# Output chunk 0 of the middle macro-blocks moved entirely to the 32×32 transpose path, with the corner transpose split out on the tensor engine

A Trainium2 kernel in Tile, reviewed for correctness before it was run.

## The reference

~~~python
import numpy as np
def setup_inputs():
    return {
        "x": np.random.randn(8192, 8192).astype(np.float32),
        "k": 1,
    }
def reference(x: np.ndarray, k: int) -> np.ndarray:
    return np.rot90(x, k)
import numpy as _np_drawn
_drawn = setup_inputs
def setup_inputs():
    _np_drawn.random.seed(146725708)
    return _drawn()
~~~

## The kernel before

This version passed the check below.

~~~python
import copy
import concourse.bass as bass
import concourse.tile as tile
from concourse import mybir
P = 128
R = 1024
T = R // P
W = 4096
G = 4
J = W // (G * P)
CH = G * P
F = G * R
SLOTS = T * J - 1
Q = 32
BY_DVE = 3
BY_POOL = 7
LAST_DVE = 6
LAST_POOL = 6
LAST_PE = [0, 1, 3, 5, 7]
BY_PE = [0]
EARLY = range(T + 2)
BOTH = EARLY[-4:]
END = T
H = 2
BUFS = 5
LINE = 1024
OFTEN = 4
FIRST_BUF = [0, 1, 2, 3, 4, 0, 1, 2, 4]
LOAD_BUF = {1: 0, 3: 3, 5: 1, 7: 2}
BACK, AGAIN = 6, 3
LEAD = 8.5
HEAD = 224
def whole_reads(nc):
    for fn in nc.m.functions:
        for block in fn.blocks:
            for n, ins in enumerate(block.instructions):
                if not isinstance(ins, mybir.InstDMACopy):
                    continue
                src = ins.ins[0]
                ap = [list(d) for d in src.ap]
                if len(ap) == 3 and ap[2][0] == 1 and ap[1][0] == ap[2][1]:
                    ap = [ap[0], [1, 1], [1, ap[1][1] * ap[2][1]]]
                    block.instructions[n] = copy.replace(
                        ins,
                        ins=[copy.replace(src, ap=ap)],
                        ant_dge_precooked=False,
                    )
class Rows:
    def __init__(self, x, top, few, cols):
        self.x, self.top, self.few, self.cols = x, top, few, cols
    def at(self, shift):
        if isinstance(shift, int):
            return self.x[self.top + shift : self.top + shift + P, self.cols][self.few, :]
        return self.x[bass.ds(self.top + shift, P), self.cols]
    def key(self):
        return (str(self.few), str(self.cols))
def key_of(v):
    if isinstance(v, bass.AP):
        return (v.tensor.name, v.offset, str(list(v.ap)))
    if isinstance(v, Rows):
        return v.key()
    return str(v)
class Op:
    def __init__(self, name, args, kwargs):
        self.name, self.args, self.kwargs, self.inc = name, args, kwargs, None
    def then_inc(self, sem, n=1):
        assert self.inc is None
        self.inc = (sem, n)
    def key(self):
        if self.name == "wait_ge":
            return (self.name, str(self.args[0]))
        named = sorted((k, key_of(v)) for k, v in self.kwargs.items())
        return (self.name, [key_of(v) for v in self.args], named, str(self.inc))
    def run(self, e, shift=0, value=None):
        if self.name == "wait_ge":
            e.wait_ge(self.args[0], self.args[1] if value is None else value)
            return
        kwargs = {k: v.at(shift) if isinstance(v, Rows) else v for k, v in self.kwargs.items()}
        i = getattr(e, self.name)(*self.args, **kwargs)
        if self.inc:
            i.then_inc(*self.inc)
class Program:
    def __init__(self):
        self.parts, self.now = {}, None
    def part(self, kk):
        self.now = self.parts.setdefault(kk, [])
    def __getattr__(self, name):
        def record(*args, **kwargs):
            op = Op(name, args, kwargs)
            self.now.append(op)
            return op
        return record
    def play(self, nc, e, first=None, times=0):
        span = range(first, first + 2 * times) if times else range(0)
        for kk, ops in self.parts.items():
            if kk not in span:
                for op in ops:
                    op.run(e)
            elif kk == first:
                self.loop(nc, e, first, times)
    def loop(self, nc, e, first, times):
        turns = [
            [op for kk in (first + 2 * i, first + 2 * i + 1) for op in self.parts[kk]]
            for i in range(times)
        ]
        for i, ops in enumerate(turns):
            assert len(ops) == len(turns[0]), (str(e.engine), i, len(ops), len(turns[0]))
            for a, b in zip(ops, turns[0]):
                assert a.key() == b.key(), (str(e.engine), i, a.key(), b.key())
        with nc.Fori(1, times + 1, engines=[e.engine]) as i:
            passed = nc.alloc_semaphore("passed") if e is nc.gpsimd else None
            waited = False
            for ops in zip(*turns):
                op = ops[0]
                if waited and op.name != "wait_ge" and passed is not None:
                    e.sem_inc(passed, 1)
                waited = op.name == "wait_ge"
                if op.name == "wait_ge":
                    n = [o.args[1] for o in ops]
                    step = n[1] - n[0]
                    assert n == [n[0] + k * step for k in range(times)]
                    assert n[0] > 0 and step >= 0
                    op.run(e, value=i * step + (n[0] - step) if step else n[0])
                    continue
                left = [v.top for o in ops for v in o.kwargs.values() if isinstance(v, Rows)]
                if left:
                    step = left[1] - left[0]
                    assert left == [left[0] + k * step for k in range(times)]
                    op.run(e, shift=i * step - step)
                else:
                    op.run(e)
def slot(kk, t, j):
    return t * J + j if kk % 2 == 0 else j * J + t
def kernel_body(tc: tile.TileContext, x: bass.AP, k: bass.AP, out: bass.AP):
    nc = tc.nc
    assert k == 1, f"only k=1 supported, got {k}"
    nc.at_finalize(whole_reads)
    N, M = x.shape
    dt = x.dtype
    macros = [(r0, c0) for r0 in range(0, N, R) for c0 in range(0, M, W)]
    KK = len(macros)
    n_out = KK * J
    n_load = KK * T
    assert T == J
    outs = [(kk, range(T), [j]) for kk in range(KK - 1) for j in range(J)]
    wide = T // END
    for t in range(0, T, END):
        outs.append((KK - 1, range(t, t + END), range(wide)))
    outs += [(KK - 1, range(T), [j]) for j in range(wide, J)]
    assert len(outs) == n_out
    outs = [(*o, [(j, g * P) for j in reversed(o[2]) for g in range(G)]) for o in outs]
    def by_pe(kk):
        if kk == 0:
            return list(range(J))
        if kk == KK - 1:
            return LAST_PE
        return BY_PE if kk < KK - 2 else [*range(0, J, 2), J - 1]
    def mixed(kk, j):
        return j == 0 and 0 < kk < KK - 1
    def whole(kk, t):
        return [j for j in by_pe(kk) if t == T - 1 or not mixed(kk, j)]
    def in_quadrants(kk, t, j):
        return j not in whole(kk, t)
    both = [mixed(kk, js[0]) for kk, _, js, _ in outs]
    moved = [in_quadrants(kk, 0, js[0]) for kk, _, js, _ in outs]
    FIRST = [n_out - J, n_out - J + 1]
    parts, evicted, seen = {}, {}, 0
    for n, (kk, ts, js, blocks) in enumerate(outs):
        if moved[n] and not both[n]:
            continue
        rows = len(ts) * P
        end = len(blocks) * rows
        ends = [F // H, F - CH, F] if kk < KK - 1 else [F // H, end]
        if kk < KK - 1 and js[0] == J - 1:
            ends = [F // H, F // H + rows, F]
        spans = [range(lo, hi, P) for lo, hi in zip([0, *ends], ends)]
        halves = [(i + (kk == KK - 1)) % H for i in range(len(spans))]
        order = [seen + i for i in range(len(spans))]
        if n in FIRST:
            tiles = [range(T // 2), range(T // 2, T)]
            if n == FIRST[0]:
                tiles = [range(T // 2), range(T // 2, T - 1), [T - 1]]
            spans = [[g * rows + t * P for g in range(G) for t in few] for few in tiles]
            halves = [1, 0, 0][: len(spans)]
            order = [seen, seen + 1, seen + 3] if n == FIRST[0] else [seen - 1, seen + 1]
        elif both[n]:
            spans = [[g * rows + (T - 1) * P for g in range(G)]]
        elif kk < KK - 1 and js[0] == 0:
            tiles = [range(T // 2), range(T // 2, T - 1), [T - 1]]
            spans = [[g * rows + t * P for g in range(G) for t in few] for few in tiles]
        parts[n] = []
        for span, h, k in zip(spans, halves, order):
            cols = [
                f
                for f in span
                if kk == KK - 1 or js[0] < J - 1 or ts[f % rows // P] < T - 1
            ]
            parts[n].append((k, h, tuple(cols)))
            evicted[k] = seen
            seen += 1
    def moved_until(n):
        return sum(moved[: n + 1])
    def turned_until(n):
        return sum(len(parts[i]) for i in range(n + 1) if i in parts)
    head = nc.alloc_sbuf_tensor("head", [P, HEAD], dt)
    ident, scratch = head[:, :P], head[:, P : P + 1]
    bufs = [nc.alloc_sbuf_tensor(f"buf{i}", [P, F], dt) for i in range(BUFS)]
    ring = nc.alloc_sbuf_tensor("ring", [P, SLOTS * CH], dt)
    for b in bufs:
        assert nc.lookup_mloc(b).addr % LINE == 0
    psum = nc.alloc_psum_tensor("psum", [P, F], mybir.dt.float32)
    ps = [psum[:, h * F // H : (h + 1) * F // H] for h in range(H)]
    corner = ps[1][:, F // H - CH :]
    s_id = nc.alloc_semaphore("s_id")
    s_land = [nc.alloc_semaphore(f"s_land{i}") for i in range(BUFS)]
    s_store = [nc.alloc_semaphore(f"s_store{i}") for i in range(BUFS)]
    s_rev = nc.alloc_semaphore("s_rev")
    s_half = nc.alloc_semaphore("s_half")
    s_ev = nc.alloc_semaphore("s_ev")
    s_corner = nc.alloc_semaphore("s_corner")
    s_freed = nc.alloc_semaphore("s_freed")
    s_act = nc.alloc_semaphore("s_act")
    s_dve = nc.alloc_semaphore("s_dve")
    s_pool = nc.alloc_semaphore("s_pool")
    def load_buf(m):
        if m < len(FIRST_BUF):
            return FIRST_BUF[m]
        return LOAD_BUF.get(m % T, OFTEN)
    def out_buf(n):
        e = n - (n_out - J)
        if e < 0:
            return load_buf(n + BACK + T if n % 2 else n - AGAIN + BACK + T)
        ends = [load_buf(n_load - 2), load_buf(n_load - 5), load_buf(n_load - 1)]
        ends += [load_buf(n_load - 7), load_buf(n_load - 3)]
        return ends[e % len(ends)]
    def before(n, b):
        return (
            [i for i in range(n_out) if i < n and out_buf(i) == b],
            [m for m in range(n_load) if m - LEAD < n and load_buf(m) == b],
        )
    def once(e):
        seen = {}
        def wait(sem, n):
            if seen.get(sem, 0) < n:
                seen[sem] = n
                e.wait_ge(sem, n)
        return wait
    def room_for(wait, n):
        b = out_buf(n)
        stores, loads = before(n, b)
        if stores and (not loads or stores[-1] > loads[-1] - LEAD):
            wait(s_store[b], 16 * len(stores))
        elif loads:
            taken(wait, loads[-1])
    def taken(wait, m):
        kk, t = divmod(m, T)
        wait(s_rev, max(rev[m, j] for j in range(J)))
        if t == T - 1 and kk < KK - 1:
            wait(s_corner, kk + 1)
    def strides(js, unit):
        for n in range(len(js), 0, -1):
            if len(js) % n:
                continue
            step = js[1] - js[0] if n > 1 else 1
            jump = js[n] - js[0] if n < len(js) else 0
            if js == [js[0] + i * jump + k * step for i in range(len(js) // n) for k in range(n)]:
                return [[jump * unit, len(js) // n]] * (n < len(js)) + [[step * unit, n]]
    def split(js):
        while js:
            n = max(n for n in range(1, len(js) + 1) if strides(js[:n], 1))
            yield js[:n]
            js = js[n:]
    pieces, rev = {}, {}
    done = 0
    for m in range(n_load):
        kk, t = divmod(m, T)
        here = whole(kk, t)
        rest = [j for j in range(J) if j not in here]
        if kk == KK - 1:
            got = [here, rest] if t < T - 1 else [here[:1], here[1:-1], rest, here[-1:]]
        elif t < T - 1:
            got = [here, rest]
        else:
            inner = [j for j in here if 0 < j < J - 1]
            got = [here[:1], [j for j in rest if j < J - 1], [J - 1], inner]
        got = [part for js in got for part in split(js)]
        pieces[m] = got
        for js in got:
            done += 1
            for j in js:
                rev[m, j] = done
    def at(v, first, dims):
        return bass.AP(
            tensor=v.tensor, offset=v[:, first : first + 1].offset, ap=[v.ap[0], *dims]
        )
    def landed(b, js):
        return at(bufs[b][:], (js[0] + 1) * CH - 1, [*strides(js, CH), [-1, CH]])
    def chunk(kk, t, js):
        if (kk, t, js[0]) == (KK - 1, T - 1, J - 1):
            return at(ring[:], 0, [[CH, 1], [1, CH]])
        places = [slot(kk, t, j) for j in js]
        assert max(places) < SLOTS
        return at(ring[:], places[0] * CH, [*strides(places, CH), [1, CH]])
    def moves(n, share):
        kk, ts, (j,), _ = outs[n]
        rows = len(ts) * P
        ends = (0, J - 1) if both[n] else (J - 1,)
        places = [slot(kk, t, j) for t in ts if t < T - 1 or j not in ends]
        ((step, tiles),) = strides(places, CH)
        for a, q in share:
            yield (
                at(
                    bufs[out_buf(n)][q * Q : q * Q + Q, :],
                    a * Q,
                    [[rows, G], [P, tiles], [1, Q]],
                ),
                at(
                    ring[a * Q : a * Q + Q, :],
                    places[0] * CH + q * Q,
                    [[P, G], [step, tiles], [1, Q]],
                ),
            )
    pairs = [(a, q) for a in range(P // Q) for q in range(P // Q)]
    def shares(n):
        d, g = (BY_DVE, BY_POOL) if n < n_out - J else (LAST_DVE, LAST_POOL)
        return pairs[:d], pairs[d : d + g], pairs[d + g :]
    def load(e, m, queue):
        r0, c0 = macros[m // T]
        b = load_buf(m)
        rows = slice(0, P)
        if m in BOTH:
            rows = slice(0 if queue is nc.scalar else 1, P, 2)
        r = r0 + m % T * P
        e.dma_start(
            out=bufs[b][rows, :], in_=Rows(x, r, rows, slice(c0, c0 + W))
        ).then_inc(s_land[b], 16)
    def queues(m):
        if m in BOTH:
            return [nc.scalar, nc.sync]
        return [nc.sync if m in EARLY and m % 2 else nc.scalar]
    def load_in_turn(e, m, queue):
        if queue not in queues(m):
            return
        b = load_buf(m)
        stores, loads = before(m - LEAD, b)
        if stores and stores[-1] > loads[-1] - LEAD:
            e.wait_ge(s_store[b], 16 * len(stores))
        else:
            taken(e.wait_ge, loads[-1])
        load(e, m, queue)
    def landings(m):
        return 16 * sum(1 + (i in BOTH) for i in range(m + 1) if load_buf(i) == load_buf(m))
    def turned_in(n):
        kk, _, (j,), _ = outs[n]
        return rev[kk * T + T - 1 - (j == J - 1 or both[n]), j]
    with tc.tile_critical():
        for m in range(BUFS):
            for e in queues(m):
                program = Program()
                program.part(-1)
                load(program, m, e)
                program.play(nc, e)
    tc.close()
    tc.compile()
    def by_gpsimd(e):
        e.part(-1)
        e.memset(ident, 0.0).then_inc(s_id, 1)
        e.wait_ge(s_id, 1)
        e.affine_select(
            out=ident,
            in_=ident,
            compare_op=mybir.AluOpType.not_equal,
            fill=1.0,
            base=0,
            pattern=[[-1, P]],
            channel_multiplier=1,
        ).then_inc(s_id, 1)
        wait = once(e)
        for n, (kk, _, js, _) in enumerate(outs):
            e.part(kk)
            if moved[n]:
                room_for(wait, n)
                wait(s_rev, turned_in(n))
                share = shares(n)[1]
                for c, (to, of) in enumerate(moves(n, share)):
                    if c == len(share) - 1:
                        wait(s_act, moved_until(n))
                        wait(s_dve, moved_until(n))
                    i = e.tensor_copy(out=to, in_=of)
                i.then_inc(s_pool, 1)
    def by_sync(e):
        e.part(-1)
        wait = once(e)
        for m in EARLY[BUFS:]:
            load_in_turn(e, m, nc.sync)
        for n, (kk, ts, js, blocks) in enumerate(outs):
            r0, c0 = macros[kk]
            rows = len(ts) * P
            b = out_buf(n)
            if moved[n]:
                wait(s_pool, moved_until(n))
            if n in parts:
                wait(s_ev, turned_until(n))
            groups = len(blocks)
            top = M - c0 - js[0] * CH - groups * P
            left = r0 + ts[0] * P
            e.dma_start(
                out=out[top : top + groups * P, left : left + rows].rearrange(
                    "(g m) f -> m g f", m=P
                ),
                in_=bufs[b][:, : groups * rows].rearrange("m (g f) -> m g f", f=rows),
            ).then_inc(s_store[b], 16)
    def by_vector(e):
        wait = once(e)
        for m in range(n_load):
            kk, t = divmod(m, T)
            e.part(kk)
            b = load_buf(m)
            n = m - T
            if n >= 0 and moved[n]:
                room_for(wait, n)
                wait(s_rev, turned_in(n))
                for to, of in moves(n, shares(n)[0]):
                    i = e.tensor_copy(out=to, in_=of)
                i.then_inc(s_dve, 1)
            e.wait_ge(s_land[b], landings(m))
            if n >= 0:
                if moved[n]:
                    e.wait_ge(s_pool, moved_until(n))
                if n in parts:
                    e.wait_ge(s_half, turned_until(n))
            for js in pieces[m]:
                if (m, js[0]) == (n_load - 1, J - 1):
                    e.wait_ge(s_half, turned_until(KK * J - J))
                if kk < KK - 1 and (t, js[0]) == (T - 1, J - 1):
                    wait(s_rev, rev[m, 0])
                    e.tensor_copy(
                        out=at(bufs[b][:], 0, [[CH, 1], [1, CH]]), in_=landed(b, js)
                    ).then_inc(s_rev, 1)
                    continue
                turn = e.transpose if in_quadrants(kk, t, js[0]) else e.tensor_copy
                turn(out=chunk(kk, t, js), in_=landed(b, js)).then_inc(s_rev, 1)
        for n in range(n_out - J, n_out):
            if moved[n]:
                room_for(wait, n)
                wait(s_rev, turned_in(n))
                for to, of in moves(n, shares(n)[0]):
                    i = e.tensor_copy(out=to, in_=of)
                i.then_inc(s_dve, 1)
    def in_turn():
        for n in parts:
            if n == FIRST[0]:
                early, late = parts[n], parts[FIRST[1]]
                yield n, early[:2]
                yield FIRST[1], late[:1]
                yield n, early[2:]
                yield FIRST[1], late[1:]
            elif n != FIRST[1]:
                yield n, parts[n]
    def by_tensor(e):
        e.part(-1)
        wait = once(e)
        e.wait_ge(s_id, 2)
        used = {}
        for n, some in in_turn():
            kk, ts, js, blocks = outs[n]
            e.part(kk)
            rows = len(ts) * P
            order = [(part, f) for part in some for f in part[2]]
            if js[0] == 0 and kk < KK - 1:
                late = parts[n][-1]
                order.sort(key=lambda o: (o[0] == late, o[1] % rows, o[1]))
            last = dict(order)
            for part, f in order:
                _, h, cols = part
                j, off = blocks[f // rows]
                t = ts[f % rows // P]
                if kk < KK - 1 and js[0] == 0 and f == parts[n][-1][2][0]:
                    m = kk * T + T - 1
                    wait(s_rev, rev[m, J - 1])
                    wait(s_freed, kk)
                    for g in range(G):
                        i = e.transpose(
                            corner[:, g * P : g * P + P],
                            bufs[load_buf(m)][:, g * P : g * P + P],
                            ident,
                        )
                    i.then_inc(s_corner, 1)
                if n == KK * J - J and h:
                    wait(s_freed, KK - 1)
                if used.get(h, part) != part:
                    wait(s_ev, evicted[used[h][0]] + 1)
                wait(s_rev, rev[kk * T + t, j])
                if part == parts[n][0] and f == last[part] and n != FIRST[1] and not both[n]:
                    room_for(wait, n)
                to = cols.index(f) * P
                i = e.transpose(
                    ps[h][:, to : to + P],
                    chunk(kk, t, [j])[:, 0, off : off + P],
                    ident,
                )
                if f == last[part]:
                    i.then_inc(s_half, 1)
                    used[h] = part
    def load_behind(n):
        kk, _, js, _ = outs[n]
        if both[n]:
            return len(shares(n)[2])
        if not moved[n]:
            if kk == 0:
                return 1 if n == 1 else None
            return len(parts[n]) - 1 if js[0] == 0 else 0
        return 3 if js[0] > 1 and n - 1 in parts else None
    def by_scalar(e):
        e.part(-1)
        wait = once(e)
        e.wait_ge(s_id, 2)
        e.copy(scratch, ident[:, :1])
        for m in EARLY[BUFS:]:
            load_in_turn(e, m, nc.scalar)
        for n, (kk, ts, js, blocks) in enumerate(outs):
            e.part(kk)
            rows = len(ts) * P
            b = out_buf(n)
            copies = list(moves(n, shares(n)[2])) if moved[n] else []
            steps = copies + parts.get(n, [])
            due = load_behind(n)
            due = len(steps) if due is None else due
            for i, step in enumerate(steps):
                if i == due:
                    load_behind_output(e, n)
                if i == 0:
                    if moved[n] or n == FIRST[1] or (kk < KK - 1 and js[0] == J - 1):
                        room_for(wait, n)
                if kk < KK - 1 and js[0] == J - 1 and i == (1 if copies else 0):
                    e.wait_ge(s_corner, kk + 1)
                    e.copy(
                        at(bufs[b][:], rows - P, [[rows, G], [1, P]]),
                        at(corner, 0, [[P, G], [1, P]]),
                    ).then_inc(s_freed, 1)
                if i < len(copies):
                    to, of = step
                    op = e.copy(to, of)
                    if i == len(copies) - 1:
                        op.then_inc(s_act, 1)
                    continue
                k, h, cols = step
                e.wait_ge(s_half, k + 1)
                run, deep = len(cols) * P, 1
                if cols[-1] - cols[0] >= run:
                    run = P * sum(f // rows == cols[0] // rows for f in cols)
                    deep = len(cols) * P // run
                e.copy(
                    at(bufs[b][:], cols[0], [[rows, deep], [1, run]]),
                    at(ps[h], 0, [[run, deep], [1, run]]),
                ).then_inc(s_ev, 1)
            if due == len(steps):
                load_behind_output(e, n)
    def load_behind_output(e, n):
        m = n + T + 1
        if m not in EARLY and m < n_load:
            load_in_turn(e, m, nc.scalar)
    for e, by, first, times in (
        (nc.sync, by_sync, None, 0),
        (nc.gpsimd, by_gpsimd, 1, 6),
        (nc.vector, by_vector, 2, 6),
        (nc.tensor, by_tensor, 2, 6),
        (nc.scalar, by_scalar, 1, 6),
    ):
        program = Program()
        by(program)
        program.play(nc, e, first, times)
    last = {out_buf(n): n for n in range(n_out)}
    for b in sorted(last, key=last.get):
        nc.sync.wait_ge(s_store[b], 16 * sum(out_buf(n) == b for n in range(n_out)))
_INS = ['x', 'k']
_OUTS = [((8192, 8192), 'float32')]
_NUMBERS = {'k': 1}
def kernel(**inputs):
    import numpy as _np
    import concourse.bacc as _bacc
    import concourse.tile as _tile
    from concourse import mybir as _mybir
    from concourse.bass_utils import run_bass_kernel_spmd as _run
    nc = _bacc.Bacc("TRN2", target_bir_lowering=False, num_devices=1)
    arrays, args = {}, []
    for name in _INS:
        if name in _NUMBERS:
            args.append(_NUMBERS[name])
            continue
        a = _np.ascontiguousarray(inputs[name])
        if a.dtype.kind in "iu":
            a = a.astype(_np.int64)
        arrays[f"in_{name}_dram"] = a
        args.append(nc.dram_tensor(f"in_{name}_dram", a.shape, _mybir.dt.from_np(a.dtype), kind="ExternalInput").ap())
    for i, (shape, dtype) in enumerate(_OUTS):
        dt = _mybir.dt.from_np(_np.dtype(dtype))
        args.append(nc.dram_tensor(f"out_{i}_dram", shape, dt, kind="ExternalOutput").ap())
    with _tile.TileContext(nc) as tc:
        kernel_body(tc, *args)
    r = _run(nc, [arrays], core_ids=[0])
    got = tuple(r.results[0][f"out_{i}_dram"] for i in range(len(_OUTS)))
    return got[0]
~~~

## The change

In macro-blocks 1 to 13 the tensor engine used to transpose the last row tile of chunk 0 and the scalar engine evicted it, while the other seven tiles went through 32×32 vector transposes and quadrant copies. The change sends all eight tiles of chunk 0 down the quadrant path, so the tensor engine keeps only the corner tile of each of these blocks. The corner code becomes a helper, `turn_corner`, which `in_turn` triggers with an empty part list. The scalar engine's next load is issued after three of the six chunk-0 copies, and the mixed form stays only in block `KK - 2`.

~~~diff
--- before.py
+++ after.py
@@ -16,9 +16,9 @@
 BY_POOL = 7
 LAST_DVE = 6
 LAST_POOL = 6
 LAST_PE = [0, 1, 3, 5, 7]
-BY_PE = [0]
+BY_PE = []
 EARLY = range(T + 2)
 BOTH = EARLY[-4:]
 END = T
 H = 2
@@ -155,9 +155,9 @@
         if kk == KK - 1:
             return LAST_PE
         return BY_PE if kk < KK - 2 else [*range(0, J, 2), J - 1]
     def mixed(kk, j):
-        return j == 0 and 0 < kk < KK - 1
+        return j == 0 and kk == KK - 2
     def whole(kk, t):
         return [j for j in by_pe(kk) if t == T - 1 or not mixed(kk, j)]
     def in_quadrants(kk, t, j):
         return j not in whole(kk, t)
@@ -281,9 +281,9 @@
         elif t < T - 1:
             got = [here, rest]
         else:
             inner = [j for j in here if 0 < j < J - 1]
-            got = [here[:1], [j for j in rest if j < J - 1], [J - 1], inner]
+            got = [[0], [j for j in rest if 0 < j < J - 1], [J - 1], inner]
         got = [part for js in got for part in split(js)]
         pieces[m] = got
         for js in got:
             done += 1
@@ -447,46 +447,53 @@
                 for to, of in moves(n, shares(n)[0]):
                     i = e.tensor_copy(out=to, in_=of)
                 i.then_inc(s_dve, 1)
     def in_turn():
-        for n in parts:
-            if n == FIRST[0]:
+        for n in range(n_out):
+            if n not in parts:
+                if outs[n][2][0] == 0:
+                    yield n, []
+            elif n == FIRST[0]:
                 early, late = parts[n], parts[FIRST[1]]
                 yield n, early[:2]
                 yield FIRST[1], late[:1]
                 yield n, early[2:]
                 yield FIRST[1], late[1:]
             elif n != FIRST[1]:
                 yield n, parts[n]
+    def turn_corner(e, wait, kk):
+        m = kk * T + T - 1
+        wait(s_rev, rev[m, J - 1])
+        wait(s_freed, kk)
+        for g in range(G):
+            i = e.transpose(
+                corner[:, g * P : g * P + P],
+                bufs[load_buf(m)][:, g * P : g * P + P],
+                ident,
+            )
+        i.then_inc(s_corner, 1)
     def by_tensor(e):
         e.part(-1)
         wait = once(e)
         e.wait_ge(s_id, 2)
         used = {}
         for n, some in in_turn():
             kk, ts, js, blocks = outs[n]
             e.part(kk)
+            if not some:
+                turn_corner(e, wait, kk)
             rows = len(ts) * P
             order = [(part, f) for part in some for f in part[2]]
-            if js[0] == 0 and kk < KK - 1:
+            if some and js[0] == 0 and kk < KK - 1:
                 late = parts[n][-1]
                 order.sort(key=lambda o: (o[0] == late, o[1] % rows, o[1]))
             last = dict(order)
             for part, f in order:
                 _, h, cols = part
                 j, off = blocks[f // rows]
                 t = ts[f % rows // P]
                 if kk < KK - 1 and js[0] == 0 and f == parts[n][-1][2][0]:
-                    m = kk * T + T - 1
-                    wait(s_rev, rev[m, J - 1])
-                    wait(s_freed, kk)
-                    for g in range(G):
-                        i = e.transpose(
-                            corner[:, g * P : g * P + P],
-                            bufs[load_buf(m)][:, g * P : g * P + P],
-                            ident,
-                        )
-                    i.then_inc(s_corner, 1)
+                    turn_corner(e, wait, kk)
                 if n == KK * J - J and h:
                     wait(s_freed, KK - 1)
                 if used.get(h, part) != part:
                     wait(s_ev, evicted[used[h][0]] + 1)
@@ -509,9 +516,9 @@
         if not moved[n]:
             if kk == 0:
                 return 1 if n == 1 else None
             return len(parts[n]) - 1 if js[0] == 0 else 0
-        return 3 if js[0] > 1 and n - 1 in parts else None
+        return 3 if js[0] == 0 or js[0] > 1 and n - 1 in parts else None
     def by_scalar(e):
         e.part(-1)
         wait = once(e)
         e.wait_ge(s_id, 2)
~~~

## The check

The check is the build for the chip, then a run in the instruction-level simulator with its race detector on. The run must end, and the outputs must be finite and agree with the reference within bounds. The ways it can end:

A. it passes
B. a data race: two accesses to the same memory (SBUF, PSUM or DRAM) that nothing orders, a PSUM bank conflict among them
C. a semaphore race: a wait that different increments can meet, or an increment or clear that is not ordered with a wait and can change what the wait sees
D. deadlock or hang: instructions wait on each other for ever, whether the build finds the cycle, the simulator stops, or the run times out
E. NaN or inf turns up in an output or on the way
F. wrong values: finite, but they differ from the reference by more than the check allows
G. a read of memory that was never written or still holds another tile's data, or an access out of bounds
H. the build refuses the kernel: no space, an operand or instruction that the hardware rules do not allow, or a check of the builder such as low-precision accumulation
I. the chip stops the program with an error

## The review, before the run

Constants: T = J = 8, KK = 16, 128 loads and 128 outputs. For kk 1 to 13 `by_pe` is now empty, `mixed` is false, `moved` is true for all j, and `parts` has no entry. `parts` holds 24 entries from kk 0 and 24 from kk 14 and 15.

**s_rev counts.** Block 0 makes 7 + 3 = 10 pieces. Blocks 1 to 13 make 7 single pieces, then [0], [1..6], [7], also 10. So load 8kk+6 is complete at s_rev = 10kk+7. At t = 7, piece [0] gives 10kk+8, [1..6] gives 10kk+9 and the corner gives 10kk+10.

**Ring reads for n = 8kk (j = 0), the main risk.** `both[n]` is now false, so `ends` is `(J - 1,)` and `moves` covers eight tiles, including slot(kk, 7, 0). That slot is written by the DVE piece [0] of load 8kk+7, so every reader needs s_rev ≥ 10kk+8.
- Pool calls `wait(s_rev, turned_in(n))`, which is 10kk+8. Safe.
- DVE is the writer, and `wait(s_rev, rev[m, 0])` before the corner copy already covers 10kk+8. Safe.
- ACT has no `turned_in` wait in `by_scalar`. Before its first copy it only calls `room_for(wait, n)`.

ACT's inherited waits:
- `out_buf(8kk)` is buffer 3. The last store there is 8kk−3 and the last load is 8kk+3. Since 8kk−3 > 8kk−5.5, `room_for` waits on `s_store[3]`, not on s_rev. That store follows only the s_pool of output 8kk−3.
- At the end of n = 8kk−1, ACT issues load 8kk+8 into buffer 4. `taken(e.wait_ge, loads[-1])` with load 8kk+6 gives s_rev ≥ 10kk+7, one short.
- At step 3 of n = 8kk, load 8kk+9 waits on `s_store[0]` of output 8kk−2. This does not help.
- The s_corner wait at n = 8kk−1 concerns the previous block.

The old version needed only 10kk+7 here, because the mixed form left t = 7 out of the copies. That tile reached ACT through `e.wait_ge(s_half, k + 1)`, behind a PE wait on s_rev. Both the exclusion and the s_half edge are gone.

From the other side, DVE writes piece [0] after s_pool(8kk−1), which follows s_act(8kk−1). That puts it after ACT's copies for 8kk−1, but not before or after those for 8kk. The engines have separate instruction streams joined only by semaphores (the Trainium skill, "Trainium Architecture — The Big Picture"), so the read and write are concurrent.

The first case is n = 8: ACT holds s_rev ≥ 17 and needs 18. Ring slot 7 still carries block 0's (t 0, j 7) data until DVE writes it. The memory is initialised, so the symptom is an unordered access with possibly stale values, not NaN.

**Later chunks on ACT.** j = 1 uses buffer 2, and `room_for` becomes `taken(8kk+7)`: s_rev ≥ 10kk+10 and s_corner ≥ kk+1. This covers j = 1 to 7. Safe.

**Corner.** PE waits on `rev[m, J - 1]` and `wait(s_freed, kk)`. ACT frees the corner once per block at j = 7. Buffer 2 is not overwritten until s_corner. PSUM bank 7 is avoided by half 1 until block 15, which waits `s_freed ≥ KK - 1`. Safe.

**Ring overwrite.** DVE waits `s_pool ≥ moved_until(n)`, and Pool increments only after s_act and s_dve. Dropping s_half for these outputs is fine.

**Loop assertions.** Over two blocks s_rev steps by 20, s_freed and s_corner by 2, s_pool/s_act/s_dve by 16. Operation keys repeat across the six turns on Pool, DVE, PE and ACT, and suppressed `once` waits repeat too. Safe.

**Deadlock.** The earlier load at step 3 needs only store 8kk−2, already queued by sync. PE's corner needs only DVE and the previous free. No cycle.

**Shapes.** The single-chunk DVE transpose [128, 1, 512] is new but consistent. Block 14 pieces are unchanged.

Least trust: ACT's copies for j = 0 in `by_scalar`.

A 4%, B 86%, C 1%, D 1%, E 0.5%, F 5%, G 1%, H 1%, I 0.5%.
Forecast: B.

## The result

The version failed with a data race.

~~~text
RaceCondition: Single-core race (core 0)
WRITE(ring) without proper synchronization with prior op READ(ring) which is Activation instruction #41, but this WRITE is only synchronized with Activation instructions through #37.
Prior Instruction I-1955 : ACT TensorCopy wait:S[s_store3]>=R[Activation_tmp_1952] out=[dt.float32@buf3_set+262208:[[4096, 32], [128, 32], [1, 32]]] in=[dt.float32@ring_set+2064448:[[32256, 32], [128, 4], [512, 8], [1, 32]]] 
Current Instruction I-837 : DVE StreamTranspose wait:S[s_half]>=24 out=[dt.float32@ring_set+3584:[[32256, 128], [1, 512]]] in=[dt.float32@buf2_set+511:[[4096, 128], [-1, 512]]]  update:S[s_rev]++1
~~~

## The repair

A later version passed the same check. Against the failing version:

~~~diff
--- before.py
+++ after.py
@@ -539,6 +539,8 @@
                 if i == 0:
                     if moved[n] or n == FIRST[1] or (kk < KK - 1 and js[0] == J - 1):
                         room_for(wait, n)
+                    if moved[n] and js[0] == 0:
+                        wait(s_rev, turned_in(n))
                 if kk < KK - 1 and js[0] == J - 1 and i == (1 if copies else 0):
                     e.wait_ge(s_corner, kk + 1)
                     e.copy(
~~~

## Why

The fault is a lost read-after-write edge from the DVE to the scalar engine on one ring slot. It appears where chunk 0 of a middle block moves wholly to the quadrant path.

**What the change removed.** With `BY_PE = []` and `mixed` narrowed to `kk == KK - 2`, `both[n]` is false for chunk 0 of blocks 1 to 13. In `moves`, `ends` becomes `(J - 1,)`, so the copies read all eight row tiles, t = 7 included. Before, t = 7 of this chunk reached the scalar engine through the tensor engine and `e.wait_ge(s_half, k + 1)`. These outputs now have no entry in `parts`, so that edge is gone. In the failing version Pool and DVE still call `wait(s_rev, turned_in(n))` before their copies. Before the first copy of such an output, `by_scalar` calls only `room_for(wait, n)`.

**Reading the message.**
- The write goes to `ring_set+3584`, which is 7 × 512, so slot 7. It reads `buf2_set+511`, which is `landed(b, [0])` in buffer 2.
- Its `S[s_half]>=24` is `turned_until(7)`, since block 0 has eight outputs of three parts each. So m − 8 = 7 and m = 15: block 1, t = 7, piece `[0]`. An odd block puts (t 7, j 0) at `j * J + t`, which is 7.
- The read starts at 2064448 = 64 × 32256 + 64. That is partition 64 and column 64 of slot 0, so a = 2 and q = 2. Its `[512, 8]` covers slots 0 to 7.
- Pair (2, 2) has index 10, the first after `BY_DVE + BY_POOL`. This is the scalar engine's first copy of output 8.

**The arithmetic.** Block 0 gives 10 increments of `s_rev` and loads 8 to 14 give seven more, so piece `[0]` of load 15 is number 18. The scalar engine holds only 17, from `taken` before it issues load 16 into buffer 4. Its `room_for` for output 8 uses buffer 3. There store 5 is later than load 11 less `LEAD` (5 > 2.5), so it waits on `s_store[3]`, as the message prints. Nothing makes it wait for increment 18.

In the other direction, the DVE write waits for load 15 to land and for `s_half` 24. Neither follows the copies of output 8, hence "only synchronized with Activation instructions through #37". The checker met the read first and so names a write after a read. The order the program needs is the write first.

**The repair.** `if moved[n] and js[0] == 0: wait(s_rev, turned_in(n))` stands before the first copy. With `both[n]` false, `turned_in(8)` is `rev[15, 0]`, which is 18. The scalar engine now waits for the write it reads, and the same holds for the other middle blocks. This restores the missing dependency, so it is a cure and does not merely silence the check. Chunks 1 to 7 need no such line: chunk 1 reaches `taken` for load 15 (buffer 2, store 4 < 6.5), which waits for `s_rev` 20, and the later chunks follow it on the same engine. For block 14 the condition also holds, but there `both` is true and `turned_in` names t = 6. The repair has no other lines.

**Not settled.** The report stops at one pair. It does not show the final output, or whether the same pair in other blocks would also have met in the wrong order.

## On a chip

Yes: the scalar engine could copy slot 7 while it still holds block 0's tile (t 0, j 7), and finite wrong values would go out with output 8. This rests on the code and on the Trainium skill, "Trainium Architecture — The Big Picture", which says that engines run in parallel and synchronise only through semaphores. A chip run is not shown.

## The review in hindsight

The review named the cause and the right letter. The deciding step was to ask each of the three copying engines which wait covers tile t = 7. It found that "ACT has no `turned_in` wait in `by_scalar`", then counted the inherited waits: "ACT holds s_rev ≥ 17 and needs 18". The predicted `s_store[3]` wait and output 8 agree with the printed message.

Two side statements are general where the first case differs. The review says of store 8kk−3 "That store follows only the s_pool of output 8kk−3", and of the DVE write that it comes "after s_pool(8kk−1)". For kk = 1 these are outputs 5 and 7 of block 0, which are not moved. There `by_sync` waits on `s_ev` and `by_vector` on `s_half`, and the message shows the latter as `S[s_half]>=24`. The conclusion is unaffected, since those waits give no order with the copies of output 8 either.

## What to carry to other kernels

When work moves from one engine's path to another, list the semaphore edges that the old path carried and find each one again on every engine that now reads the data. Where several engines share one copy, check each engine's own wait, since a wait on two of them does nothing for the third unless the third is itself ordered behind one of them. A wait inherited from buffer reuse must be counted: here it stood at 17 and the read needed 18.
